# A change to a kernel

A Trainium2 kernel in raw Bass. Each change is traced through the code before it is run; then its result is given, and at the end why.

## The inputs

From the reference program:

~~~python
D_MODEL = 1024
BATCH = 1
SEQ = 512
DEPTH = 2
DEC_BATCH = 8
DEC_SEQ = 4
PAST_LEN = 2048
PAGE_SIZE = 128
N_MIXERS = 2
N_NSA = (DEPTH + 1) // 2
N_GDN = DEPTH // 2
MEM_LEN = 256
HEAD_DIM = 64
NSA_HEADS = 12
NSA_KV_HEADS = 2
NSA_GROUP = NSA_HEADS // NSA_KV_HEADS
NSA_WIDTH = NSA_HEADS * HEAD_DIM
NSA_KV_COLS = NSA_KV_HEADS * HEAD_DIM
CMP_STRIDE = 16
CMP_BLOCK = 2 * CMP_STRIDE
CMP_HIDDEN = 128
SLC_BLOCK = 64
SLC_TOPN = 16
WINDOW = 512
SLC_QBLOCK = 64
WIN_QBLOCK = 128
GDN_HEADS = 6
GDN_DK = 128
GDN_DV = 128
GDN_WIDTH = GDN_HEADS * GDN_DV
GDN_CONV = 4
GDN_CONV_CH = 2 * GDN_HEADS * GDN_DK + GDN_HEADS * GDN_DV
GDN_CHUNK = 64
XA_HEADS = 4
XA_DIM = 64
XA_WIDTH = XA_HEADS * XA_DIM
MIX_WIDTH = NSA_WIDTH + XA_WIDTH
NSA_MIX_IN = NSA_WIDTH + 6 * NSA_KV_COLS + 3 * NSA_HEADS
NSA_IN = NSA_MIX_IN + XA_WIDTH
GDN_MIX_IN = GDN_CONV_CH + GDN_WIDTH + 2 * GDN_HEADS
GDN_IN = GDN_MIX_IN + XA_WIDTH
D_FF = 4 * D_MODEL
NORM_EPS = 1e-6
L2_EPS = 1e-6
NEG_INF = -1e30
~~~

The reference program's inputs, by name, type and shape:

~~~text
x_prompt: float32 [1, 512, 1024]
x_sample: float32 [8, 4, 1024]
mem_prompt: float32 [1, 256, 1024]
cache_nsa_kv: float32 [160, 128, 1, 4, 2, 64]
cache_nsa_win: float32 [8, 1, 512, 2, 2, 64]
state_gdn_s: float32 [8, 1, 6, 128, 128]
state_gdn_conv: float32 [8, 1, 3, 2304]
cache_mem_kv: float32 [8, 2, 256, 2, 4, 64]
page_table: int32 [8, 16]
norm_mix_g: float32 [2, 1024]
norm_mem_g: float32 [2, 1024]
w_mem_kv: float32 [2, 1024, 512]
nsa_w_in: float32 [1, 1024, 1828]
cmp_pe_k: float32 [1, 32, 64]
cmp_w1_k: float32 [1, 32, 64, 128]
cmp_w2_k: float32 [1, 128, 64]
cmp_pe_v: float32 [1, 32, 64]
cmp_w1_v: float32 [1, 32, 64, 128]
cmp_w2_v: float32 [1, 128, 64]
gdn_w_in: float32 [1, 1024, 3340]
gdn_conv_w: float32 [1, 4, 2304]
gdn_a_log: float32 [1, 6]
gdn_dt_bias: float32 [1, 6]
gdn_norm_g: float32 [1, 128]
w_out: float32 [2, 1024, 1024]
norm_ffn_g: float32 [2, 1024]
w_up: float32 [2, 1024, 4096]
w_down: float32 [2, 4096, 1024]
final_norm_g: float32 [1024]
~~~

## The kernel

This version passes the check below. Parts that the changes do not touch are left out, as marked.

~~~python
from contextlib import ExitStack
import numpy as np
import concourse.bass as bass
from concourse import mybir
F32 = mybir.dt.float32
I32 = mybir.dt.int32
ALU = mybir.AluOpType
ACT = mybir.ActivationFunctionType
AX = mybir.AxisListType
P = 128
D = 1024
KT = D // P
TP, NS, DT = 512, 8, 4
TS = NS * DT
TT_ = TP + TS
HALF = TT_ // 2
MEM = 256
NKV, NG, HD = 2, 6, 64
# ... lines 19 to 22 left out
NCP = TP // 16 - 1
# ... lines 24 to 31 left out
NSA_T, GDN_T = 15, 27
ROWS = 64
Q0, CK, CV, SK, SV, WK, WV, XQ0, GT = 0, 6, 7, 8, 9, 10, 11, 12, 14
GQ, GK, GV, GZ, XQ1, BA = 0, 6, 12, 18, 24, 26
class Table:
    def __init__(self, *parts):
        self.at, self.size = {}, 0
        for name, *shape in parts:
            n = int(np.prod(shape))
            self.at[name] = (self.size, tuple(shape))
            self.size += n
COMMON = Table(("ident", P), ("ones", P), ("g_mix", 2, KT), ("g_mem", 2, KT), ("g_ffn", 2, KT), ("g_fin", KT),
               ("pe", 2, 16), ("w2", 2, HD), ("conv_w", 18, 4), ("g_o", 1), ("a_log", GH), ("dt_bias", GH),
               ("eps", 1), ("one", 1), ("onecol", 47))
PROMPT_T = Table(("dist", TP), ("cdist", 4, NCP), ("cvis", 4), ("nslope", 12))
# ... lines 47 to 50 left out
def view(ap, *shape):
    if len(shape) < 2:
        return ap
    names = "abcd"[:len(shape)]
    return ap.rearrange(f"p ({' '.join(names)}) -> p {' '.join(names)}", **dict(zip(names[1:], shape[1:])))
class Arena:
    def __init__(self, t, lo, hi):
        self.t, self.lo, self.hi = t, lo, hi
    def take(self, *shape, rows=P):
        n = int(np.prod(shape))
        assert self.lo + n <= self.hi, (self.lo, n, self.hi)
        ap = self.t[0:rows, self.lo:self.lo + n]
        self.lo += n
        return view(ap, *shape)
    def table(self, tb):
        ap = self.take(tb.size)
        return ap, {k: view(ap[:, o:o + int(np.prod(s))], *s) for k, (o, s) in tb.at.items()}
# ... lines 68 to 78 left out
def build(nc, x_in, mem_in, w_in, common_in, prompt_in, sample_in, gdn_in, pages_in, win_in, mcache_in, conv_in,
          state_in, table_in, y_out, kv_out, win_out, conv_out_p, conv_out_s, state_out_p, state_out_s, mem_out):
    with ExitStack() as ctx:
        sem = lambda name: ctx.enter_context(nc.semaphore(name))
        TOTAL = 53060
        sbuf = ctx.enter_context(nc.sbuf_tensor("sbuf", [P, TOTAL], F32))
        pages_sb = ctx.enter_context(nc.sbuf_tensor("page_table", [1, NS * NPAGE], I32))
        psum = ctx.enter_context(nc.psum_tensor("psum", [P, 8, 512], F32))
        bank = lambda b: psum[:, b, :]
        both = lambda j: psum[:, 2 * j:2 * j + 2, 0:HALF]
        halves_of = lambda ap: view(ap, 2, HALF)
        banks = lambda b, n: psum[:, b:b + n, :].rearrange("p a n -> p (a n)")
        top = Arena(sbuf, 0, TOTAL)
        _, C = top.table(COMMON)
        common_ap = sbuf[:, 0:COMMON.size]
        xT = top.take(KT, TT_)
        hT = top.take(KT, TT_)
        ring = [top.take(2048) for _ in range(4)]
# ... lines 97 to 101 left out
        big = lambda: Arena(sbuf, big0, big0 + 16384)
        pj = lambda: Arena(sbuf, pj0, pj0 + NSA_T * TT_)
        rest = lambda: Arena(sbuf, work0, TOTAL)
# ... lines 105 to 109 left out
        after_norm = lambda: Arena(sbuf, norm_end, TOTAL)
        persist = after_norm()
        gsamp = persist.take(36, rows=TS)
        pebias = persist.take(2)
        free0 = persist.lo
        free = lambda: Arena(sbuf, free0, TOTAL)
        a = free()
        mkv0 = a.take(1024)
        mkv0_end = a.lo
# ... lines 119 to 122 left out
        rstdm = a.take(MEM)
        mkv1_tmp = a.take(1024)
        proj = pj().take(NSA_T, TT_)
        page = [view(sbuf[:, big0 + 8192 * s:big0 + 8192 * (s + 1)], NPAGE, 512) for s in range(2)]
        mcache = [view(sbuf[:, big0 + 8192:big0 + 16384], NS, 1024), None]
# ... lines 128 to 134 stand in the diff
        s_sb = [a.take(4, TP) for _ in range(2)] + [None]
        qs = a.take(2, TP)
        vn = a.take(2, 4, P)
        a = free()
        s_sb[2] = a.take(4, TP)
        scp = [a.take(2, 32) for _ in range(3)]
        ptp = [a.take(4, P) for _ in range(3)]
# ... lines 142 to 150 stand in the diff
        sample_ap, ST = a.table(SAMPLE_T)
        S_NEW, S_WIN, S_WNEW, S_CMP = PAST, PAST + DT, PAST + DT + WIN, PAST + 2 * DT + WIN
        ssc = a.take(S_CMP + NCB + 1, rows=ROWS)
        pts = a.take(20, ROWS)
        ptcs = a.take(ROWS, rows=NCB)
        rank = ring[3][0:ROWS, :]
# ... lines 157 to 172 left out
        wcache = [ring[2][:, 1024 * s:1024 * (s + 1)] for s in range(2)]
        u = view(sbuf[:, pj0 + 8192 - FFT * TT_:pj0 + 8192], FFT, TT_)
# ... lines 175 to 177 left out
        mcache[1] = view(sbuf[:, pj0:pj0 + 8192], NS, 1024)
# ... lines 179 to 188 left out
        mb[1] = memory_buffers(a)
# ... lines 190 to 194 left out
        cacc = gdn_b.take(2, TP)
        rinv = rstd[:, 0:HALF]
        a = Arena(sbuf, small_end, TOTAL)
# ... lines 198 to 201 left out
        sg = [view(cacc.rearrange("p a n -> p (a n)"), NS, P), None, a.take(NS, P)]
# ... lines 203 to 211 left out
        in_panel = [sem(f"in_panel{s}") for s in range(4)]
        in_cmp = [sem(f"in_cmp{s}") for s in range(2)]
        in_pages = [sem(f"in_pages{s}") for s in range(2)]
        in_mcache, in_mkv1, in_conv = sem("in_mcache"), sem("in_mkv1"), sem("in_conv")
        in_state = [sem(f"in_state{i}") for i in range(3)]
        stored, mem_stored = sem("stored"), sem("mem_stored")
        state_stored = [sem(f"state_stored{i}") for i in range(3)]
        chain_act, chain_dve = sem("chain_act"), sem("chain_dve")
        mem_sq, mem_ss, mem_std, memn_ready, memkv_ready = map(sem, ("mem_sq", "mem_ss", "mem_std", "memn_ready",
                                                                     "memkv_ready"))
        pe_out = sem("pe_out")
        act_out = sem("act_out")
# ... lines 224 to 230 left out
        vg_done, vg_ready, w1_used, pab_ready, phid_ready, pkv_done, pkv_ready = map(
            sem, ("vg_done", "vg_ready", "w1_used", "pab_ready", "phid_ready", "pkv_done", "pkv_ready"))
        xtp_ready, psum_ready, kcp_zeroed = sem("xtp_ready"), sem("psum_ready"), sem("kcp_zeroed")
# ... lines 234 to 259 left out
        GEMMS = [("mem", 4), ("nsa_in", 8), ("w1", 2), ("window", 1), ("out0", 4), ("up0", 16), ("down0", 16),
                 ("gdn_in", 14), ("out1", 4), ("up1", 16), ("down1", 16)]
        TILES = dict(mem=4, nsa_in=NSA_T, out0=8, up0=32, down0=8, gdn_in=GDN_T, out1=8, up1=32, down1=8)
        wbase, obase, src, free_at = {}, {}, [], []
        w = o = n_src = 0
        for name, n in GEMMS:
            wbase[name], obase[name] = w, o
            for j in range(n):
                src.append(None if name == "window" else n_src)
                n_src += name != "window"
                if name in ("w1", "window"):
                    free_at.append(name)
                elif name == "mem":
                    free_at.append(o + j + 1)
                elif name.startswith("down"):
# ... lines 275 to 282 left out
        def panel_uses(slot, i):
            return i // 4 + 1 - (1 if slot == 2 and i > wbase["window"] else 0)
        ident, ones = C["ident"], C["ones"]
        block = ctx.enter_context(nc.Block())
        @block.sync
        def _(sp):
            sp.dma_start(common_ap, common_in).then_inc(in_common, 16)
            sp.dma_start(memT, mem_in).then_inc(in_mem, 16)
            def panel(i):
                slot = i % 4
                if i >= 4:
                    f = free_at[i - 4]
                    if f == "w1":
                        sp.wait_ge(w1_used, NS + 1)
                    elif f == "window":
                        sp.wait_ge(seq_done, NS)
                        for b in range(2):
                            sp.wait_ge(win_stored[b], 16 * (NS // 2))
                    else:
                        sp.wait_ge(pe_out, f)
                sp.dma_start(ring[slot], w_in[src[i]]).then_inc(in_panel[slot], 16)
            panel(0)
            sp.dma_start(xT, x_in).then_inc(in_x, 16)
# ... lines 306 to 317 stand in the diff
                    v = sp.value_load(pages_sb[0:1, s * NPAGE + p:s * NPAGE + p + 1], min_val=0, max_val=NPHYS - 1)
                    sp.dma_start(page[s % 2][:, p, cols], pages_in[bass.ds(v, 1), :, cols].rearrange("a p n -> (a p) n"))\
                        .then_inc(landed[s % 2], 16)
            def for_compression(s):
                if s >= 2:
                    sp.wait_ge(w1_used, s)
                pages(s, slice(0, 2 * P), in_cmp)
            def for_attention(s):
                if s >= 2:
                    sp.wait_ge(seq_done, s - 1)
                pages(s, slice(2 * P, 4 * P), in_pages)
                if s == 0:
                    sp.wait_ge(pe_out, 4 + NSA_T)
                if s >= 2:
                    sp.wait_ge(win_stored[s % 2], 16 * (s // 2))
                sp.dma_start(wcache[s % 2], win_in[s]).then_inc(in_pages[s % 2], 16)
            sp.wait_ge(mix_mem, 5)
            sp.dma_start(prompt_ap, prompt_in).then_inc(in_prompt_t, 16)
            for_compression(0)
            for_attention(0)
            sp.wait_ge(prompt_done, 24)
            sp.dma_start(sample_ap, sample_in).then_inc(in_sample_t, 16)
# ... lines 340 to 344 left out
            for i in range(15, wbase["gdn_in"] + 14):
                if i == 15:
                    sp.wait_ge(smax_ready, NS)
                panel(i)
                if i == wbase["gdn_in"] + 3:
                    sp.wait_ge(pe_out, obase["gdn_in"])
                    sp.wait_ge(dve_out, 16)
                    sp.dma_start(mcache[1], mcache_in[1].rearrange("s p n -> p s n")).then_inc(in_mcache, 16)
                    sp.dma_start(gdn_ap, gdn_in).then_inc(in_gdn_t, 16)
                    sp.dma_start(mkv[1], mem_out[1]).then_inc(in_mkv1, 16)
                    sp.dma_start(cbuf, conv_in).then_inc(in_conv, 16)
            for i in range(wbase["out1"], wbase["out1"] + 4):
                panel(i)
            for h in range(GH):
                if h == 0:
                    sp.wait_ge(conv_done, 19)
                    sp.wait_ge(mix_mem, 10)
                    sp.wait_ge(conv_stored, 32)
                if h >= 3:
                    sp.wait_ge(state_stored[h % 3], 16 * (h // 3))
                sp.dma_start(sg[h % 3], state_in[h]).then_inc(in_state[h % 3], 16)
            for i in range(wbase["up1"], n_panels):
                panel(i)
        @block.gpsimd
        def _(pool):
            for l in range(2):
                pool.wait_ge(memkv_ready, 2 * l + 2)
                pool.dma_start(mem_out[l], (mkv0, mkv1_tmp)[l]).then_inc(mem_stored, 16)
            pool.wait_ge(act_out, 12)
            pool.dma_start(kv_out, proj[:, CK:WV + 1, :]).then_inc(stored, 16)
# ... lines 375 to 390 left out
            pool.wait_ge(mem_stored, 32)
            pool.wait_ge(conv_stored, 32)
            for b in range(2):
                pool.wait_ge(win_stored[b], 16 * (NS // 2))
            for b in range(3):
# ... lines 396 to 404 stand in the diff
            pe.transpose(bank(0)[0:TS, 192:228], proj[0:36, GT, TP:TT_], ident[0:36, 0:36])
            for br, tile in enumerate((SV, WV)):
# ... lines 407 to 425 stand in the diff
            for kv in range(NKV):
                last = mm(bank(7)[0:NCP, 64 * kv:64 * kv + 64], phid[:, 1, kv, 0:NCP], C["w2"][:, 1, :],
                          start=True, stop=True)
            last.then_inc(pkv_done, 1)
            pe.wait_ge(pkv_ready, 1)
            pe.wait_ge(kcp_zeroed, 1)
            pe.wait_ge(vg_ready, 1)
            def scores(n):
# ... lines 434 to 438 left out
                for kv in range(NKV):
                    r = slice(64 * kv, 64 * kv + 64)
                    q = qs[r, g % 2, P * qt:P * (qt + 1)]
                    mm(bank(kv)[:, 0:nk], q, proj[r, SK, 0:nk], start=True, stop=True)
                    mm(bank(2 + kv)[:, 0:nk], q, proj[r, WK, 0:nk], start=True, stop=True)
                mm(bank(4)[:, 0:2 * NCP], qs[:, g % 2, P * qt:P * (qt + 1)], kcp, start=True, stop=True)\
                    .then_inc(ps_done, 1)
            def values(n):
                g, qt = n // 4, n % 4
                pe.wait_ge(pp_ready, n + 1)
                def turn(q):
# ... lines 450 to 455 left out
                    else:
                        for kv in range(NKV):
                            last = pe.transpose(pt[0:NCP, P * kv:P * (kv + 1)], scp[n % 3][:, kv, 0:NCP], ident)
# ... lines 459 to 462 left out
                for q in range(qt + 2):
# ... lines 464 to 466 left out
                    for kv in range(NKV):
# ... lines 468 to 481 left out
        def act_nsa_prompt(act, own):
            f = act.activation
            act.wait_ge(vg_done, 1)
            f(gnat, view(bank(0)[:, 0:192], 4, 48)[:, :, 0:36], ACT.Sigmoid)
            f(gsamp, bank(0)[0:TS, 192:228], ACT.Sigmoid)
# ... lines 487 to 497 stand in the diff
                    .then_inc(phid_ready, 1)
            act.wait_ge(pkv_done, 1)
            act.wait_ge(kcp_zeroed, 1)
            for kv in range(NKV):
                r = slice(64 * kv, 64 * kv + 64)
                f(kcp[r, kv, :], bank(6)[r, 0:NCP], ACT.Copy)
            f(vcp, bank(7)[0:NCP, 0:P], ACT.Copy).then_inc(pkv_ready, 1)
            def queries(g):
                if g >= 2:
                    act.wait_ge(ps_done, 4 * (g - 1))
                f(qs[:, g % 2, :], proj[:, Q0 + g, 0:TP], ACT.Copy, scale=HD ** -0.5).then_inc(qs_ready, 1)
            def exps(n, rows):
# ... lines 510 to 514 left out
                for kv in range(NKV if 3 in rows else 0):
                    last = f(scp[n % 3][:, kv, 0:NCP], scp[n % 3][:, kv, 0:NCP], ACT.Exp, bias=st[:, 4 + kv:5 + kv],
# ... lines 517 to 519 left out
            def turned(n, q):
                pt = bank(5 + (groups(n) + q) % 2)
                act.wait_ge(pt_done, groups(n) + q + 1)
                if q <= n % 4:
                    f(ptp[(groups(n) + q) % 3].rearrange("p r q -> p (r q)"), pt, ACT.Copy).then_inc(pt_ready, 1)
                else:
                    f(ptc.rearrange("p r q -> p (r q)"), pt[0:NCP, 0:2 * P], ACT.Copy).then_inc(pt_ready, 1)
# ... lines 527 to 529 left out
            for n in range(24):
                for q in range(n % 4 + 2):
                    turned(n, q)
                    if n < 23 and n % 4 == 0 and q == 1:
                        exps(n + 1, range(4))
                    elif n < 23 and q in (1, 2):
                        exps(n + 1, range(2 * q - 2, 2 * q))
                    if q == 1 and n % 4 == 2 and n // 4 + 2 < NG:
                        queries(n // 4 + 2)
# ... lines 539 to 555 stand in the diff
                g, qt = n // 4, n % 4
                nk, st, s, sc = P * (qt + 1), stp[:, n % 3, :], s_sb[n % 3], scp[n % 3]
                dve.wait_ge(ps_done, n + 1)
                if n >= 3:
                    dve.wait_ge(pt_done, groups(n - 2))
                slope = lambda kv: PT["nslope"][:, 6 * kv + g:6 * kv + g + 1]
                for r in range(4):
                    stt(out=s[:, r, 0:nk], in0=PT["dist"][:, TP - nk:TP], scalar=slope(r % 2), in1=bank(r)[:, 0:nk],
                        op0=ALU.mult, op1=ALU.add)
                for kv in range(NKV):
                    last = stt(out=sc[:, kv, 0:NCP], in0=PT["cdist"][:, qt, :], scalar=slope(kv),
                               in1=bank(4)[:, NCP * kv:NCP * (kv + 1)], op0=ALU.mult, op1=ALU.add)
# ... lines 568 to 570 left out
                dve.tensor_reduce(st[:, 4:6], sc[:, :, 0:NCP], AX.X, ALU.max, negate=True)\
                    .then_inc(pmax_ready, 1)
            def scaled(n):
# ... lines 574 to 580 left out
                tt(sc[:, :, 0:NCP], sc[:, :, 0:NCP], bcast(st[:, 20:22], P, 2, NCP), ALU.mult)\
# ... lines 582 to 594 left out
        def pe_nsa_sample(pe):
            mm = pe.matmul
            w1 = [view(ring[kind], 16, P) for kind in range(2)]
            def compress(s, quarters):
# ... lines 599 to 605 left out
                for quarter in quarters:
                    kind, half = quarter // 2, quarter % 2
                    for lp in range(8):
                        last = mm(bank(6 + kind)[:, 2 * P * half:2 * P * (half + 1)], w1[kind][:, 8 * half + lp, :],
                                  page[s % 2][:, :, P * kind + 16 * lp:P * kind + 16 * lp + 16],
                                  start=lp == 0, stop=lp == 7)
                if 3 in quarters:
                    last.then_inc(w1_used, 1)
            def compressed(s):
                pe.wait_ge(hid_ready, s + 1)
                for kv in range(NKV):
                    mm(bank(6)[64 * kv:64 * kv + 64, 0:NCB], C["w2"][:, 0, :], chid[:, 0, kv, 0:NCB],
                       start=True, stop=True)
                for kv in range(NKV):
                    last = mm(bank(6)[0:NCB, P + 64 * kv:P + 64 * kv + 64], chid[:, 1, kv, 0:NCB], C["w2"][:, 1, :],
# ... lines 621 to 629 left out
            def scores(s):
# ... lines 631 to 634 left out
                pg, kn = page[s % 2], slice(TP + DT * s, TP + DT * (s + 1))
# ... lines 636 to 638 left out
                mm(bank(5)[0:ROWS, 0:DT], qb, proj[:, SK, kn], start=True, stop=True)
                mm(bank(5)[0:ROWS, DT:2 * DT], qb, proj[:, WK, kn], start=True, stop=True)
# ... lines 641 to 645 left out
            def turn(s, to, at, n):
                for j in range(n):
                    last = pe.transpose(to[:, ROWS * j:ROWS * (j + 1)], ssc[:, at + P * j:at + P * (j + 1)],
# ... lines 649 to 696 left out
        def act_nsa_sample(act, own):
            f = act.activation
            def halves(s):
                act.wait_ge(w1_used, s + 2)
# ... lines 701 to 708 left out
            def hidden(s):
                if s:
                    act.wait_ge(kvc_done, s)
                for kind in range(2):
                    act.wait_ge(hsum_ready, 2 * s + kind + 1)
# ... lines 714 to 719 left out
                f(vc[:, s % 2, :], bank(6)[0:NCB, P:2 * P], ACT.Copy).then_inc(kvc_ready, 1)
            halves(0)
            hidden(0)
            for s in range(NS):
# ... lines 724 to 727 left out
                f(grt, bank(7)[0:ROWS, 256:292], ACT.Copy).then_inc(vnew_ready, 1)
# ... lines 729 to 736 left out
                f(ptn[:, 1, :], bank(3)[0:DT, 4 * ROWS:5 * ROWS], ACT.Copy).then_inc(spt_ready, 1)
# ... lines 738 to 748 left out
                f(ptn[:, 0, :], bank(4)[0:DT, 64:128], ACT.Copy).then_inc(spt_ready, 1)
                if s < NS - 1:
                    hidden(s + 1)
        def dve_nsa_sample(dve, own):
# ... lines 753 to 756 left out
            def queries(s):
# ... lines 758 to 765 left out
                dve.tensor_copy(vst[:, 1, :], proj[:, WV, kn]).then_inc(qb_ready, 1)
            def half_sum(s):
                dve.wait_ge(cab_ready, s + 1)
                for kind in range(2):
                    h = [cab[:, kind, i, :].rearrange("p (k c) -> p k c", k=2) for i in range(2)]
                    tt(h[0][:, :, 0:NCB], h[0][:, :, 0:NCB], h[1][:, :, 1:NCB + 1], ALU.add).then_inc(hsum_ready, 1)
            queries(0)
            half_sum(0)
            for s in range(NS):
# ... lines 775 to 793 left out
                tt(ssc[:, 0:PAST], banks(0, 4)[0:ROWS, :], ST["b_slc"][0:ROWS, :], ALU.add).then_inc(slc_biased, 1)
# ... lines 795 to 828 left out
        HALVES = ((0, 3), (3, 6))
# ... lines 830 to 853 left out
        def pe_gdn(pe):
# ... lines 855 to 859 left out
            pe.transpose(bank(6)[0:TS, 64:76], gproj[0:12, BA, TP:TT_], ident[0:12, 0:12]).then_inc(ba_done, 1)
# ... lines 861 to 996 left out
        def column_squares(act, first, tiles, src_):
            for c in range(tiles):
                if c >= 2:
                    act.wait_ge(cn_ss, first + c - 1)
                act.activation(sq[:, c % 2, :], src_(c), ACT.Square).then_inc(cn_sq, 1)
        def row_roots(act, first, tiles, scale):
            act.wait_ge(cn_ss, first + tiles)
            act.activation(rinv[0:2 * tiles, :], bank(7)[0:2 * tiles, 0:HALF], ACT.Sqrt,
                           bias=C["eps"][0:2 * tiles, :], scale=scale).then_inc(cn_std, 1)
        def act_gdn(act, own):
# ... lines 1007 to 1012 left out
            f(spl, spl, ACT.Ln, bias=C["one"]).then_inc(gat_ready, 1)
            for ci, (R, cols, squares, merges) in enumerate(CHUNKS):
# ... lines 1015 to 1061 left out
                for h in range(GH):
                    act.wait_ge(vns_done, h + 1)
                    f(vnw[0:R, h, :], bank(3 + h % 2)[0:R, 0:P], ACT.Copy).then_inc(vns_ready, 1)
                act.wait_ge(qs_done, GH)
                f(mixT[:, 0:GH, cols], view(bank(5)[:, 0:GH * TS], GH, TS), ACT.Copy).then_inc(qs_read, 1)
# ... lines 1067 to 1069 left out
        def dve_convolution(dve, own):
# ... lines 1071 to 1073 left out
            for c in range(18):
                x, acc = gproj[:, c, 0:TP], cacc[:, c % 2, :]
                dve.wait_ge(act_out, done + c + 1)
# ... lines 1077 to 1101 left out
        def dve_gdn(dve, own):
# ... lines 1103 to 1113 left out
            dve.tensor_copy(sst1, C["one"]).then_inc(ban_ready, 1)
# ... lines 1115 to 1128 left out
            for ci, (R, cols, squares, merges) in enumerate(CHUNKS):
# ... lines 1130 to 1133 left out
                half = lambda t, x: t[0:R, HALVES[x][0]:HALVES[x][1], 0:R]
# ... lines 1135 to 1162 left out
                for x in range(2):
# ... lines 1164 to 1167 left out
                    tt(half(tt_, x), half(pwt, x), heads(ident, 3), ALU.add).then_inc(inv_dve[x], 1)
                    n[x].dve += 1
                def add(t, pair, x):
                    return tt(half(t, x), half(t, x), from_bank(pair, x), ALU.add)
                for k in range(squares):
# ... lines 1173 to 1177 left out
                    for x in range(2):
# ... lines 1179 to 1183 left out
                        add(tt_, BC, x).then_inc(inv_dve[x], 1)
                        n[x].dve += 1
                for k in range(merges):
                    for x in range(2):
# ... lines 1188 to 1192 left out
                        add(tt_, BC, x).then_inc(inv_dve[x], 1)
                        n[x].dve += 1
                        if k < merges - 1:
                            add(tn, BB, x).then_inc(inv_dve[x], 1)
# ... lines 1197 to 1208 left out
                for h in range(GH):
# ... lines 1210 to 1215 left out
                    tt(sg[h % 3], sg[h % 3], view(banks(6, 2), NS, P), ALU.add).then_inc(snew_ready, 1)
# ... lines 1217 to 1228 left out
        def _(pe):
            mm = pe.matmul
            def square_sums(n, k, at=None):
                at = k if at is None else at
                pe.wait_ge(sq_ready, at + n * KT + 1)
                for half in range(2):
                    last = mm(both(3)[:, half, :], ones, halves_of(sq[:, k % 2, :])[:, half, :],
                              start=k == 0, stop=k == KT - 1)
                last.then_inc(sq_used, 1)
            def gemm(name, ktiles, rhs, inputs=None, norm=None):
                wb, tiles, eb = wbase[name], TILES[name], evac_base[name]
                evac = act_out if name in ("nsa_in", "up0", "gdn_in", "up1") else dve_out
                per = 8 if ktiles == KT else 2
                def tile(i, j, t):
                    if not isinstance(t, int) or t >= 2:
                        pe.wait_ge(evac, eb + t - 1)
                    elif name[:4] == "down":
                        pe.wait_ge(act_out, evac_base[f"up{name[4]}"] + 31 + t)
                    for k in range(ktiles):
                        hp = j // 2 if ktiles == KT else 2 * j + k // 16
                        slot = (wb + hp) % 4
                        if (ktiles == KT and j % 2 == 0 and k == 0) or (ktiles != KT and k % 16 == 0):
                            pe.wait_ge(in_panel[slot], 16 * (panel_uses(slot, wb + hp) + i))
                        if ktiles == KT:
                            lhs = view(ring[slot], KT, 256)[:, k, P * (j % 2):P * (j % 2 + 1)]
                        else:
                            lhs = view(ring[slot], 16, P)[:, k % 16, :]
                        if inputs and j == 0:
                            pe.wait_ge(inputs[0], inputs[1] + k + 1)
                        for half in range(2):
                            last = mm(both(j % 2)[:, half, :], lhs, halves_of(rhs[:, k, :])[:, half, :],
                                      start=k == 0, stop=k == ktiles - 1)
                    last.then_inc(pe_out, 1)
# ... lines 1262 to 1285 left out
            def memory_kv():
                for l in range(2):
                    pe.wait_ge(memn_ready, KT * (l + 1))
                    pe.wait_ge(in_panel[2 * l], 16)
                    wk, wv = view(ring[2 * l], KT, MEM), view(ring[2 * l + 1], KT, MEM)
# ... lines 1291 to 1294 left out
                    last.then_inc(pe_out, 1)
                    pe.wait_ge(in_panel[2 * l + 1], 16)
# ... lines 1297 to 1300 left out
                    last.then_inc(pe_out, 1)
            def memory_attention(l):
                pr = (proj, gproj)[l]
                xq = (XQ0, XQ1)[l]
                kmem, vmem = view(mkv[l][:, 0:512], 2, MEM), view(mkv[l][:, 512:1024], 2, MEM)
                b = mb[l]
                pe.wait_ge(act_out, (NSA_T, NSA_T + 32 + GDN_T)[l])
                if l:
                    pe.wait_ge(in_mkv1, 16)
                else:
                    pe.wait_ge(memkv_ready, 2)
# ... lines 1312 to 1320 left out
                def sample_scores():
                    pe.wait_ge(in_mcache, 16 * (l + 1))
                    pe.wait_ge(qm_ready, l + 1)
                    pe.wait_ge(xs_ready, 5 * l + 3)
                    for s in range(NS):
                        for hp in range(2):
                            last = mm(bank(0)[:, 0:MEM], b["qm"][:, MEM * s + P * hp:MEM * s + P * (hp + 1)],
                                      mcache[l][:, s, MEM * hp:MEM * (hp + 1)],
                                      start=s == hp == 0, stop=s == NS - 1 and hp == 1)
                    last.then_inc(xm_ready, 1)
                def values(n):
# ... lines 1332 to 1350 left out
                    else:
                        for s in range(NS):
                            for hp in range(2):
                                for m in range(2):
                                    last = mm(bank(6)[:, 64 * hp + 8 * s:64 * hp + 8 * s + 8],
                                              mcache[l][:, s, 512 + MEM * m + P * hp:512 + MEM * m + P * (hp + 1)],
                                              pt[:, m, 0, 16 * s + 8 * hp:16 * s + 8 * hp + 8],
                                              start=m == 0, stop=m == 1)
                    last.then_inc(xo_done, 1)
                scores(0)
# ... lines 1361 to 1366 stand in the diff
                    elif n == 2:
                        sample_scores()
                    values(n)
            memory_sums()
            for k in range(KT):
                square_sums(0, k)
            memory_kv()
            gemm("nsa_in", KT, hT, inputs=(h_ready, 0))
            memory_attention(0)
            pe_nsa_prompt(pe)
            pe_nsa_sample(pe)
            pe.wait_ge(seq_done, NS)
            gemm("out0", KT, mixT, norm=1)
            gemm("up0", KT, hT, inputs=(h_ready, KT))
            gemm("down0", FFT, u, inputs=(u_ready, 0), norm=2)
# ... lines 1382 to 1388 left out
        def _(act):
            own = Chain(act, chain_act)
            f = act.activation
            def norm(n):
# ... lines 1393 to 1403 left out
                f(halves_of(rstd), both(3), ACT.Sqrt, bias=C["eps"], scale=1.0 / D).then_inc(std_ready, 1)
            def convolved(t):
                if 2 <= t < 20:
                    act.wait_ge(conv_acc, t - 1)
                    f(gproj[:, t - 2, 0:TP], cacc[:, t % 2, :], ACT.Silu).then_inc(conv_done, 1)
                if t == 22:
                    act.wait_ge(conv_acc, 19)
                    f(gproj[:, 0:18, TP:TT_], sacc.rearrange("p c s t -> p c (s t)"), ACT.Silu).then_inc(conv_done, 1)
                if t == GZ + GH:
                    act.wait_ge(act_out, evac_base["gdn_in"] + GZ + GH)
# ... lines 1414 to 1416 left out
            def copy_out(name, dst, after=lambda t: None):
                for t in range(TILES[name]):
                    act.wait_ge(pe_out, obase[name] + t + 1)
                    f(halves_of(dst[:, t, :]), both(t % 2), ACT.Copy).then_inc(act_out, 1)
                    after(t)
            def up_out(l):
                with act.Fori(0, 16) as i:
                    for j in range(2):
                        dst = u[:, bass.ds(2 * i + j, 1), :].rearrange("p a n -> p (a n)")
                        act.wait_ge(pe_out, obase[f"up{l}"] + 1 + j + 2 * i)
                        act.nop(nofuse=True)
                        f(halves_of(dst), both(j), ACT.Relu).then_inc(act_out, 1)
                        act.wait_ge(act_out, evac_base[f"up{l}"] + 1 + j + 2 * i)
                        act.nop(nofuse=True)
                        f(dst, dst, ACT.Square).then_inc(u_ready, 1)
            def memory_norm():
# ... lines 1433 to 1436 left out
                f(rstdm, bank(0)[:, 0:MEM], ACT.Sqrt, bias=C["eps"], scale=1.0 / D).then_inc(mem_std, 1)
            def memory_kv():
                for l in range(2):
                    for half in range(2):
                        act.wait_ge(pe_out, 2 * l + half + 1)
                        f((mkv0, mkv1_tmp)[l][:, 512 * half:512 * (half + 1)], bank(1 + 2 * l + half), ACT.Copy)\
                            .then_inc(memkv_ready, 1)
            def memory_attention(l):
                b = mb[l]
# ... lines 1446 to 1450 left out
                    for r in range(heads):
                        last = f(b["sm"][n % 2][:, r, :], bank(2 * (n % 2) + r // 2)[:, MEM * (r % 2):MEM * (r % 2 + 1)]
                                 if n < 4 else bank(0)[:, 0:MEM], ACT.Exp, scale=HD ** -0.5,
                                 bias=b["stat"][:, n % 2, r:r + 1], accum_out=b["stat"][:, n % 2, 4 + r:5 + r])
                    last.then_inc(xs_ready, 1)
# ... lines 1456 to 1461 stand in the diff
                        act.wait_ge(xo_done, 5 * l + n - 1)
                    for m in range(2):
                        last = f(b["pt"][n % 2][:, m, 0:heads, :].rearrange("p r q -> p (r q)"),
                                 bank(4 + m)[:, 0:P * heads], ACT.Copy)
                    last.then_inc(xpt_ready, 1)
# ... lines 1467 to 1474 left out
            copy_out("nsa_in", proj)
# ... lines 1476 to 1492 left out
        def _(dve):
# ... lines 1494 to 1501 left out
            def residual(name):
                for t in range(8):
                    dve.wait_ge(pe_out, obase[name] + t + 1)
                    x = halves_of(xT[:, t, :])
                    tt(x, x, both(t % 2), ALU.add).then_inc(dve_out, 1)
            def memory_kv():
                dve.wait_ge(mem_std, 1)
                own(dve.reciprocal(rstdm, rstdm))
                for l in range(2):
                    for k in range(KT):
                        stt(out=memn[:, l, k, :], in0=memT[:, k, :], scalar=C["g_mem"][:, l, k:k + 1], in1=rstdm,
                            op0=ALU.mult, op1=ALU.mult).then_inc(memn_ready, 1)
            def memory_attention(l):
                b = mb[l]
                pr, xq = (proj, gproj)[l], (XQ0, XQ1)[l]
                own(dve.memset(b["qm"], 0.0))
                dve.wait_ge(act_out, (NSA_T, NSA_T + 32 + GDN_T)[l])
                for hp in range(2):
                    for hh in range(2):
                        r = slice(64 * hh, 64 * hh + 64)
                        dst = b["qm"][r, :].rearrange("p (s c) -> p s c", s=NS)
                        at = P * hp + 8 * hp + 4 * hh
                        last = dve.tensor_copy(dst[:, :, at:at + DT],
                                               pr[r, xq + hp, TP:TT_].rearrange("p (s t) -> p s t", s=NS))
# ... lines 1526 to 1539 left out
                def output(n):
                    dve.wait_ge(xo_done, 5 * l + n + 1)
                    if n < 4:
                        dve.tensor_copy(mixT[:, 6:8, P * n:P * (n + 1)], view(bank(6)[:, 0:2 * P], 2, P))\
                           .then_inc(mix_mem, 1)
                    else:
                        for hh in range(2):
                            r = slice(64 * hh, 64 * hh + 64)
                            o = bank(6)[r, 0:P].rearrange("p (h s c) -> p h s c", h=2, s=NS)
                            last = dve.tensor_copy(
                                mixT[r, 6:8, TP:TT_].rearrange("p h (s t) -> p h s t", s=NS),
                                o[:, :, :, 4 * hh:4 * hh + DT])
                        last.then_inc(mix_mem, 1)
                maxima(0)
                maxima(1)
                for n in range(5):
# ... lines 1556 to 1561 stand in the diff
                        output(n - 1)
# ... lines 1563 to 1568 stand in the diff
            residual("out0")
            norm(1, C["g_ffn"][:, 0, :])
            residual("down0")
            norm(2, C["g_mix"][:, 1, :])
            dve_convolution(dve, own)
# ... lines 1574 to 1576 left out
            norm(3, C["g_ffn"][:, 1, :])
            residual("down1")
            norm(4, C["g_fin"])
def constants():
# ... lines 1581 to 1588 left out
    d = ar(P)[:, None] + TP - P - ar(TP)[None]
    c["dist"] = np.where(d >= 0, d, -NEG).astype(f)
    pos = ar(P)[:, None, None] + P * ar(4)[None, :, None]
    d = pos - (16 * ar(NCP) + 31)[None, None]
# ... lines 1593 to 1596 left out
    kv, g, t = row // 32, row % 32 // 4, row % 4
# ... lines 1598 to 1626 left out
def pack(tb, parts):
    out = [np.ascontiguousarray(np.asarray(parts[k], np.float32).reshape(P, -1)) for k in tb.at]
    assert [a.shape[1] for a in out] == [int(np.prod(s)) for _, s in tb.at.values()], [a.shape for a in out]
    return np.concatenate(out, 1)
def kernel(**inputs):
# ... lines 1632 to 1653 left out
    heads = lambda x: x.reshape(-1, NKV, NG, HD).transpose(0, 2, 1, 3).reshape(x.shape[0], -1)
    gates = w[:, 1536:1572].reshape(D, NKV, NG, 3)[..., [1, 2, 0]].transpose(0, 2, 3, 1).reshape(D, 36)
# ... lines 1656 to 1660 left out
    w1 = np.stack([lpair(a[k][0]).reshape(P, 2048) for k in ("cmp_w1_k", "cmp_w1_v")])
    panels = np.concatenate([wide(a["w_mem_kv"][0]), wide(a["w_mem_kv"][1]), wide(nsa_in), w1, wide(out0),
                             wide(a["w_up"][0]), tall(a["w_down"][0]), wide(gdn_w), wide(wo[1]),
                             wide(a["w_up"][1]), tall(a["w_down"][1])])
    kv = a["cache_nsa_kv"][:, :, 0]
    ck = kv[:, :, 0:2].reshape(NPHYS, 8, 8, 2, 2, NKV, HD).transpose(0, 3, 6, 4, 2, 5, 1).reshape(NPHYS, P, 256)
# ... lines 1667 to 1673 left out
    arrays = dict(
        x=np.concatenate([cols(a["x_prompt"][0]), cols(a["x_sample"].reshape(TS, D))], 2),
        mem=cols(a["mem_prompt"][0]), w=panels, common=pack(COMMON, c), prompt=pack(PROMPT_T, c),
        sample=pack(SAMPLE_T, c), gdn=pack(GDN_TB, c), pages=pages, win=win, mcache=np.concatenate([mk, mv], 3),
# ... lines 1678 to 1683 left out
    for name, v in arrays.items():
        v = np.ascontiguousarray(v)
        ins[f"in_{name}"] = v
        args.append(nc.dram_tensor(f"in_{name}", v.shape, mybir.dt.from_np(v.dtype), kind="ExternalInput").ap())
    for name, shape in outs.items():
        args.append(nc.dram_tensor(f"out_{name}", shape, F32, kind="ExternalOutput").ap())
# ... lines 1690 to 1708 left out
~~~

## The check

Each version is built for the chip and then run in the instruction-level simulator with its race detector on. The run must end, and the outputs must be finite and agree with the reference within bounds. A version can fail by a data race, a semaphore race, a deadlock, NaN or inf, wrong values, a read of memory that it has not written, or a refusal by the build. The simulator fills memory that was never written with NaN and refuses most reads of bytes that still belong to an earlier tile.

## Change 1, to the kernel above

~~~diff
--- before.py
+++ after.py
@@ -128,7 +128,12 @@
         def memory_buffers(a):
             return dict(sm=[a.take(4, MEM) for _ in range(2)], pt=[a.take(2, 4, P) for _ in range(2)],
                         stat=a.take(2, 16), qm=a.take(NS * (2 * P + 16)))
-        mb = [memory_buffers(Arena(sbuf, mkv0_end, TOTAL)), None]
+        a = Arena(sbuf, mkv0_end, TOTAL)
+        mb = [memory_buffers(a), None]
+        CX = NKV * TP // 16 + 2
+        xtp = a.take(2, 8, CX)
+        pab = a.take(2, 2, CX)
+        phid = a.take(2, 2, 32)
         mkv = [mkv0, None]
         a = Arena(sbuf, big0 + 8192, big0 + 16384)
         prompt_ap, PT = a.table(PROMPT_T)
@@ -142,9 +147,6 @@
         ptc = a.take(2, P, rows=NCP)
         stp = a.take(3, 24)
         gnat = a.take(4, 36)
-        xtp = a.take(2, 8, 2, 32)
-        pab = a.take(2, 2, 64)
-        phid = a.take(2, 2, 32)
         kcp = a.take(2, NCP)
         vcp = a.take(P, rows=NCP)
         a = free()
@@ -306,12 +308,12 @@
             for i in range(1, 4):
                 panel(i)
             sp.dma_start(pages_sb[:, :], table_in).then_inc(in_table, 16)
-            sp.wait_ge(memn_ready, 2 * KT)
-            sp.wait_ge(pe_out, 4)
-            sp.wait_ge(mem_stored, 32)
-            sp.dma_start(mcache[0], mcache_in[0].rearrange("s p n -> p s n")).then_inc(in_mcache, 16)
             for i in range(4, 14):
                 panel(i)
+                if i == 8:
+                    sp.wait_ge(memn_ready, 2 * KT)
+                    sp.wait_ge(mem_stored, 32)
+                    sp.dma_start(mcache[0], mcache_in[0].rearrange("s p n -> p s n")).then_inc(in_mcache, 16)
             sp.wait_ge(in_table, 16)
             def pages(s, cols, landed):
                 for p in range(NPAGE):
@@ -396,9 +398,37 @@
                 pool.wait_ge(state_stored[b], 16 * (GH // 3))
         ident, ones = C["ident"], C["ones"]
         groups = lambda n: sum(m % 4 + 2 for m in range(n))
+        def compress_prompt(pe):
+            w1 = [view(ring[kind], 16, P) for kind in range(2)]
+            pe.wait_ge(in_panel[0], 16 * panel_uses(0, wbase["w1"]))
+            pe.wait_ge(in_panel[1], 16 * panel_uses(1, wbase["w1"] + 1))
+            pe.wait_ge(xtp_ready, 1)
+            for kind in range(2):
+                for half in range(2):
+                    at = CX * (2 * kind + half)
+                    for lp in range(8):
+                        last = pe.matmul(bank(7)[:, at:at + CX], w1[kind][:, 8 * half + lp, :], xtp[:, kind, lp, :],
+                                         start=lp == 0, stop=lp == 7)
+            last.then_inc(w1_used, 1)
+        def chunks_of_prompt(dve):
+            dve.wait_ge(act_out, CV + 1)
+            for kind in range(2):
+                for kv in range(NKV):
+                    src_ = proj[64 * kv:64 * kv + 64, CK + kind, 0:TP].rearrange("p (c l two) -> p two l c", two=2, l=8)
+                    for two in range(2):
+                        dve.tensor_copy(xtp[64 * two:64 * two + 64, kind, :, 32 * kv:32 * kv + 32], src_[:, two, :, :])
+                last = dve.tensor_copy(xtp[:, kind, :, 64:66],
+                                       C["pe"][:, kind, :].rearrange("p (half l) -> p l half", half=2))
+            last.then_inc(xtp_ready, 1)
+        def block_sums_of_prompt(dve, own):
+            dve.wait_ge(pab_ready, 1)
+            own(dve.tensor_tensor(pebias, pab[:, :, 0, 64], pab[:, :, 1, 65], ALU.add))
+            for kind in range(2):
+                part = pab[:, kind, :, 0:64].rearrange("p h (k c) -> p h k c", k=2)
+                dve.tensor_tensor(phid[:, kind, :, 0:NCP], part[:, 0, :, 0:NCP], part[:, 1, :, 1:NCP + 1], ALU.add)\
+                    .then_inc(psum_ready, 1)
         def pe_nsa_prompt(pe):
             mm = pe.matmul
-            w1 = [view(ring[kind], 16, P) for kind in range(2)]
             pe.wait_ge(mix_mem, 5)
             for j in range(4):
                 pe.transpose(bank(0)[:, 48 * j:48 * j + 36], proj[0:36, GT, P * j:P * (j + 1)], ident[0:36, 0:36])
@@ -407,19 +437,6 @@
                 for j in range(4):
                     last = pe.transpose(bank(1 + br)[:, P * j:P * (j + 1)], proj[:, tile, P * j:P * (j + 1)], ident)
             last.then_inc(vg_done, 1)
-            pe.wait_ge(in_panel[0], 16 * panel_uses(0, wbase["w1"]))
-            pe.wait_ge(in_panel[1], 16 * panel_uses(1, wbase["w1"] + 1))
-            for kind in range(2):
-                for lp in range(16):
-                    mm(bank(3)[:, kind:kind + 1], w1[kind][:, lp, :], C["pe"][:, kind, lp:lp + 1],
-                       start=lp == 0, stop=lp == 15)
-            pe.wait_ge(xtp_ready, 1)
-            for kind in range(2):
-                for half in range(2):
-                    for lp in range(8):
-                        last = mm(bank(4 + kind)[:, 64 * half:64 * half + 64], w1[kind][:, 8 * half + lp, :],
-                                  xtp[:, kind, lp, :, :].rearrange("p k c -> p (k c)"), start=lp == 0, stop=lp == 7)
-            last.then_inc(w1_used, 1)
             pe.wait_ge(phid_ready, 2)
             for kv in range(NKV):
                 mm(bank(6)[64 * kv:64 * kv + 64, 0:NCP], C["w2"][:, 0, :], phid[:, 0, kv, 0:NCP], start=True, stop=True)
@@ -487,11 +504,6 @@
             for br in range(2):
                 last = f(vn[:, br, :, :].rearrange("p j c -> p (j c)"), bank(1 + br), ACT.Copy)
             last.then_inc(vg_ready, 1)
-            act.wait_ge(w1_used, 1)
-            own(f(pebias, bank(3)[:, 0:2], ACT.Copy))
-            for kind in range(2):
-                last = f(pab[:, kind, :, :].rearrange("p h c -> p (h c)"), bank(4 + kind)[:, 0:P], ACT.Copy)
-            last.then_inc(pab_ready, 1)
             for kind in range(2):
                 act.wait_ge(psum_ready, kind + 1)
                 f(phid[:, kind, :, 0:NCP], phid[:, kind, :, 0:NCP], ACT.Silu, bias=pebias[:, kind:kind + 1])\
@@ -539,17 +551,6 @@
         def dve_nsa_prompt(dve, own):
             tt, ts, stt = dve.tensor_tensor, dve.tensor_scalar, dve.scalar_tensor_tensor
             dve.memset(kcp, 0.0).then_inc(kcp_zeroed, 1)
-            for kind in range(2):
-                for kv in range(NKV):
-                    src_ = proj[64 * kv:64 * kv + 64, CK + kind, 0:TP].rearrange("p (c l two) -> p two l c", two=2, l=8)
-                    for two in range(2):
-                        last = dve.tensor_copy(xtp[64 * two:64 * two + 64, kind, :, kv, :], src_[:, two, :, :])
-            last.then_inc(xtp_ready, 1)
-            dve.wait_ge(pab_ready, 1)
-            for kind in range(2):
-                part = pab[:, kind, :, :].rearrange("p h (k c) -> p h k c", k=2)
-                tt(phid[:, kind, :, 0:NCP], part[:, 0, :, 0:NCP], part[:, 1, :, 1:NCP + 1], ALU.add)\
-                    .then_inc(psum_ready, 1)
             dve.wait_ge(in_prompt_t, 16)
             dve.wait_ge(vg_ready, 1)
             def biased(n):
@@ -1361,6 +1362,8 @@
                 scores(1)
                 if l:
                     row_sums(pe, 0, 12)
+                else:
+                    compress_prompt(pe)
                 for n in range(5):
                     if n < 2:
                         scores(n + 2)
@@ -1456,6 +1459,9 @@
                 def turned(n):
                     if l and n == 0:
                         row_roots(act, 0, 12, 1.0)
+                    elif n == 0:
+                        act.wait_ge(w1_used, 1)
+                        f(pab.rearrange("p k h c -> p (k h c)"), bank(7)[:, 0:4 * CX], ACT.Copy).then_inc(pab_ready, 1)
                     heads = 4 if n < 4 else 1
                     act.wait_ge(xt_done, 5 * l + n + 1)
                     if n >= 2:
@@ -1556,6 +1562,8 @@
                     scaled(n)
                     if l and n == 0:
                         row_reciprocals(dve, 24, 1)
+                    elif n == 0:
+                        block_sums_of_prompt(dve, own)
                     if n < 3:
                         maxima(n + 2)
                     if n:
@@ -1563,6 +1571,7 @@
                 output(4)
             memory_kv()
             norm(0, C["g_mix"][:, 0, :])
+            chunks_of_prompt(dve)
             memory_attention(0)
             dve_nsa_prompt(dve, own)
             dve_nsa_sample(dve, own)
~~~

### Trace

1. Hunks in order.
- Buffers: `xtp` becomes `[2, 8, 66]`, `pab` `[2, 2, 66]`, and `phid` keeps its shape. All three now follow `mb[0]` in the arena that starts at `mkv0_end`.
- Prompt arena: those three takes vanish, so `kcp` and `vcp` slide down.
- SP: the `mcache[0]` load moves behind `panel(8)` and loses its `pe_out` 4 wait.
- New functions: `compress_prompt` (PE, bank 7, `w1_used`), `chunks_of_prompt` (DVE, `xtp_ready`) and `block_sums_of_prompt` (DVE, `pebias`, `phid`, `psum_ready`).
- The old PE, ACT and DVE blocks go (banks 3, 4, 5).
- New calls sit in `memory_attention(0)` on PE, ACT (`turned`) and DVE, with one more after `norm(0)`.

2. Space. `mb[0]` takes 2048 + 2048 + 32 + 8·272 = 6304 floats; `xtp` 1056, `pab` 264, `phid` 128. With `mkv0` (1024) the end is free0 + 8776. Lines 97 to 101 are left out, so free0 is not printed. If `mixT` shares `hT`, the sum is 606 + 2·4352 + 8192 + 16384 + 8160 + 1632 + 38 = 43716, leaving 9344 floats. That fits by 568 floats. If `mixT` were separate, even the old `mb[0]` would not fit, so the sharing is the consistent layout.

3. Does the new `xtp`, at free0 + 7328, lie on memory-phase data such as `mkv1_tmp`? Lines 119 to 122 are left out. The old `mcache[0]` load into big0 + 8192 waited for `memn_ready`, `pe_out` 4 and `mem_stored` 32. Those are exactly the last uses of `memT`, `memn` and `mkv1_tmp`; `memn` and `mkv1_tmp` lie in `big`. Their sizes with the square buffer and `rstdm` (4096 + 1024 + 2048 + 256) also fit a half of it, 8192 floats. Further, before the change `own(dve.memset(b["qm"], 0.0))` had no wait on PE reading `memn`, which would race if `memn` lay in the free area. `xtp` therefore most likely lands on unused bytes.

4. Does the moved `mcache[0]` load still follow PE's reads of `memn`? `panel(7)` waits on `free_at[3]`, which is `o + j + 1` = 4. That is `pe_out` 4 on the same SP queue, ahead of the load. `memn_ready` 16 and `mem_stored` 32 remain. SP cannot stall for good there: `mem_stored` depends on `memkv_ready` 4, which ACT gives before `copy_out("nsa_in", proj)`.

5. Does `compress_prompt` get its weights? w1 is panels 12 and 13 (4 mem + 8 nsa_in), slots 0 and 1. `panel_uses(0, 12)` = 4, hence 64, and slot 0 receives panels 0, 4, 8, 12. SP issues both in `range(4, 14)`, before `sp.wait_ge(mix_mem, 5)`. They wait only for nsa_in tiles, which PE finishes before attention. Closed.

6. `chunks_of_prompt`: `act_out` 8 covers tiles 0 to 7, so CK = 6 and CV = 7 are evacuated; ACT alone increments it, in tile order. The source is `[64, 8, 32]` and the target `xtp[64*two:.., kind, :, 32*kv:+32]` is `[64, 8, 32]`. The pe copy is `[P, 8, 2]` into columns 64:66. Every column is thus written before use. The inc sits on the last copy only; VectorE's queue is strict FIFO, and the Trainium skill states that the next op does not start until the pipe empties, except where a next op is not held. The copies have a single tensor input each, and PE waits on that final inc. The copies preceding it are on the same in-order engine, so no earlier completion is left behind.

7. Arithmetic. Group (kind, half) lands at `CX*(2*kind+half)` = 0, 66, 132, 198, ending at 264 of 512 columns of bank 7. Flattened `pab` has the same order. Weight index 8·half + lp meets pe entry half·8 + lp in column 64 + half. So `pab[:, kind, 0, 64] + pab[:, kind, 1, 65]` is the full 16-term bias the old code formed. Block columns 32·kv + c match `(k c)` with k = 2; the sum takes c 0..30 and 1..31, 31 entries, as before.

8. Four groups with `start` share one bank. A later start clears bits, not data, over the bank, and each group ends before the next begins, so nothing is overwritten. Closed by PSUM rule 2.

9. Who else touches bank 7 then? `both(3)` is banks 6 and 7: `norm(0)`'s sums, read by ACT's Sqrt before `std_ready`. PE passed `inputs=(h_ready, 0)` in nsa_in, which needs that root. Printed memory attention uses banks 0 to 3, 4 to 5 and 6; for l = 1 bank 7 already serves `row_roots` in the same place. Later `pkv` writes bank 7 after `phid_ready` 2, which follows `psum_ready`, `pab_ready` and thus ACT's read. Ordered.

10. Deadlock? PE: scores(0), scores(1), compress (needs `xtp_ready`, panels), then the loop. DVE issues the chunk copies before `maxima(0)`, so `xtp_ready` depends on nothing in attention. ACT in `turned(0)` waits `w1_used` 1, needing only PE's compress. DVE waits `pab_ready` after `scaled(0)` and before `maxima(2)`. Could ACT need `maxima(2)` before `turned(0)`? The ACT loop is left out, but for l = 1 `row_roots` stands in the same `turned(0)` and `row_reciprocals` at the same DVE place, fed by PE's `row_sums` at the same PE place. The shape is the same, so no cycle appears.

11. `pebias` is written under `own` before the two `psum_ready` incs on DVE, and ACT's Silu waits `psum_ready`. The two `pab` inputs both start at partition 0. Sample code reads `pebias` later on ACT.

12. `kcp` moves to free0 + 4248, now inside `pt[1]` (4096 to 5120) rather than `qm`; `vcp` too. DVE's memset follows `output(4)`, which waits `xo_done` 5; PE's values(3), the last reader of `pt[1]`, precedes that in order. ACT writes `vcp` after `pkv_done`, itself behind `mix_mem` 5. Nothing overlaps.

13. `phid` (8648 to 8776) may sit under sample buffers. `sample_ap` loads after `prompt_done` 24, and PE reads `phid` before any prompt scores. Removed waits: ACT's `w1_used` 1 and DVE's `pab_ready` both reappear. Counts for `w1_used` in `halves` (s + 2) and `panel` (NS + 1) still start from one prompt inc.

14. No fault was found. The riskiest new access is DVE's write of `xtp` beyond `mb[0]`, whose prior owner, if there is one, is in unseen lines. Next is PE's write of bank 7, closed by `inputs=(h_ready, 0)`. The forecast is a pass, with remaining risk in the left-out allocation lines.

Verdict before the run: it passes the check (chance of passing: 86 in 100).

### Result

The version failed with a data race.

~~~text
PsumBankConflict: PSUM bank conflict (core 0): PE WRITE(psum) and the earlier Activation READ(psum) both use PSUM bank 1, partitions 0-31, and nothing orders them: the earlier instruction is Activation instruction #19 and engine PE is only synchronized with Activation instructions through #18.
Prior Instruction I-9722 : ACT Activation wait:S[pe_out]>=1 out=[dt.float32@sbuf_set+43748:[[53060, 128], [1, 512]]] in=[dt.float32@psum_set+512:[[4096, 128], [1, 512]], 0, 1, 0] func=ActivationFunctionType.Copy  update:S[memkv_ready]++1
Current Instruction I-4323 :  PE Matmult out=[dt.float32@psum_set+512:[[4096, 128], [1, 272]]] in=[dt.float32@sbuf_set+5230:[[53060, 128], [1, 272]], dt.float32@sbuf_set+9310:[[53060, 128], [1, 128]]] start_tensor_calc=True stop_tensor_calc=False tile_size=(128, 128) tile_position=(0, 0) 
~~~

## Trying a fix

The PE line writes bank 1 (psum+512), 272 columns, from hT and ring[0] with start True: `nsa_in` tile 0, k = 0, half 1 of `both(0)`. The Activation line is `memory_kv`, l = 0, half = 0: `bank(1)` into `mkv0`, wait `pe_out` 1. Formerly SP waited `mem_stored` 32 before `panel(4)`, so PE's `in_panel[0]` wait also implied all four ACT copies. The change puts that wait after `panel(8)`; `panel(4)` now follows only `pe_out` 1, a PE count. Tiles 0 and 1 write banks 0 to 3, and later PE work reuses bank 4. PE must therefore wait for `memkv_ready` 4 once, before the gemm; that covers banks 1 to 4 and leaves the load where the change put it.

~~~diff
--- before.py
+++ after.py
@@ -1375,4 +1375,5 @@
                 square_sums(0, k)
             memory_kv()
+            pe.wait_ge(memkv_ready, 4)
             gemm("nsa_in", KT, hT, inputs=(h_ready, 0))
             memory_attention(0)
~~~

The fourth `memkv_ready` follows all four ACT copies, so no later PE write can meet them. ACT's copies need only `pe_out` 1 to 4, already given by PE, and stand before `copy_out`, so no cycle appears. No space or later count changes. The message puts `mkv0` at 43748, so the new buffers end at 52524 of 53060. What remains is a second fault in the moved compression that this stop hid, or in left-out memory-phase lines. Chance of passing: 86 in 100.

The patched version passed the check.

The run confirms that the wait cures the race and, in the simulator, that nothing was hidden; it was not run on a chip. It adds slightly more order than needed. "PE must therefore wait for `memkv_ready` 4" is false: 3 covers banks 1 to 3, and bank 4 is next written behind `act_out` 15, provided that ACT's copies stand before `copy_out`. "Stand before `copy_out`" rests partly on left-out lines.

## Why change 1 failed

TensorE must not write a PSUM bank in a 32-partition quadrant where ScalarE may still read that bank, and here both use all partitions; in `nsa_in` `tile` makes no `evac` wait for `t` below 2, so those tiles relied wholly on SP's queue order. By the Trainium skill's PSUM page a chip does not arbitrate: overlap raises `PSUM_COLLISION` and can spoil the data. How often they would overlap was not measured.

The trace in hindsight. Step 4 went wrong by omission. It quoted the moved waits and asked only whether the `mcache[0]` load still follows the last use of `memn` and whether SP can stall there; step 3 likewise read `mem_stored` as a guard of SBUF buffers. Neither asked what else stood behind that wait on SP's queue. Step 9 looked at bank 7 alone. Step 13 listed waits that were removed but not the moved `mem_stored` wait, and step 14 therefore placed the remaining risk elsewhere.

The printed code showed it: `memory_kv` on ACT reads banks 1 to 4, in `nsa_in` `tile` waits on `evac` only for `t >= 2`, and `free_at` for a mem panel is `o + j + 1`, a PE count. No printed wait on PE named `memkv_ready` before the gemm.

Two smaller slips. Step 2 put free0 at 43716, 32 too low, so the margin is 536 floats, not 568. Step 6 leaned on VectorE's pipeline flush, which the Trainium skill's VectorE page says is no data-visibility fence. The patched version keeps those copies unchanged. Steps 5, 7 and 8 recount correctly.

To carry over. When a wait is moved later on a DMA queue, list every transfer that now goes ahead of it, and for each of them, and for each engine waking on them, find what still orders its accesses after the work that the wait had covered: in PSUM by bank and quadrant, in SBUF by bytes.
